# A change to a kernel

A Trainium2 kernel in raw Bass. Each change is traced through the code before it is run; then its result is given, and at the end why.

## The inputs

From the reference program:

~~~python
D_MODEL = 1024
BATCH = 1
SEQ = 256
DEPTH = 2
GRID_W = 64
CTX_LEN = 256
N_EVEN = (DEPTH + 1) // 2
N_ODD = DEPTH // 2
DN_ALPHA = (2 * DEPTH) ** 0.25
DN_BETA = (8 * DEPTH) ** -0.25
LN_EPS = 1e-6
D_FF = 2816
HY_W = D_MODEL // 2
HY_ORDER = 2
HY_IN = (HY_ORDER + 1) * HY_W
HY_EMB = 33
HY_FO = 64
HY_TARGET = 1e-2
HY_FAST = 0.3
HY_SLOW = 1.5
RW_W = D_MODEL - HY_W
RW_N = 64
RW_H = RW_W // RW_N
RW_DECAY_LORA = 64
RW_A_LORA = 64
RW_GATE_LORA = 128
RW_GN_EPS = 64e-5
RW_IN = 3 * RW_W + 2 * RW_DECAY_LORA + 2 * RW_A_LORA + RW_GATE_LORA
EV_IN = HY_IN + RW_IN
GLA_H = 4
GLA_DK = D_MODEL // 2
GLA_DV = D_MODEL
GLA_HK = GLA_DK // GLA_H
GLA_HV = GLA_DV // GLA_H
GLA_GATE_LORA = 16
GLA_NORMALIZER = 16.0
GLA_CHUNK = 64
GLA_EPS = 1e-5
OD_IN = 2 * GLA_DK + 2 * GLA_DV + 2 * GLA_GATE_LORA
kernel_name = "hyena_rwkv7_gla_prefix_trunk"
~~~

The reference program's inputs, by name, type and shape:

~~~text
x: float32 [1, 256, 1024]
c: float32 [1, 1024]
ctx: float32 [1, 256, 1024]
c_ctx: float32 [1024]
ada_w: float32 [2, 1024, 9216]
ada_b: float32 [2, 9216]
ln_g: float32 [2, 3, 1024]
ln_b: float32 [2, 3, 1024]
ffn_wg: float32 [2, 2, 1024, 2816]
ffn_wu: float32 [2, 2, 1024, 2816]
ffn_wd: float32 [2, 2, 2816, 1024]
ev_w_in: float32 [1, 1024, 3456]
ev_w_out: float32 [1, 1024, 1024]
hy_conv_w: float32 [1, 3, 1536]
hy_conv_b: float32 [1, 1536]
hy_f_w1: float32 [1, 33, 64]
hy_f_b1: float32 [1, 64]
hy_f_freq1: float32 [1, 64]
hy_f_w2: float32 [1, 64, 64]
hy_f_b2: float32 [1, 64]
hy_f_freq2: float32 [1, 64]
hy_f_w3: float32 [1, 64, 2048]
hy_skip: float32 [1, 2, 512]
rw_mu: float32 [1, 1920]
rw_w0: float32 [1, 2, 512]
rw_w_up: float32 [1, 2, 64, 512]
rw_a0: float32 [1, 2, 512]
rw_a_up: float32 [1, 2, 64, 512]
rw_g_up: float32 [1, 128, 512]
rw_k_k: float32 [1, 512]
rw_k_a: float32 [1, 512]
rw_r_k: float32 [1, 8, 64]
rw_gn_g: float32 [1, 512]
rw_gn_b: float32 [1, 512]
od_w_in: float32 [1, 1024, 3104]
od_w_out: float32 [1, 1024, 1024]
gla_g_up: float32 [1, 2, 16, 512]
gla_g_b: float32 [1, 2, 512]
gla_norm_g: float32 [1, 256]
~~~

## The kernel

This version passes the check below. Parts that the changes do not touch are left out, as marked.

~~~python
import math
from contextlib import ExitStack
import numpy as np
import concourse.bass as bass
from concourse import mybir
F32 = mybir.dt.float32
F32R = mybir.dt.float32r
U8 = mybir.dt.uint8
ALU = mybir.AluOpType
ACT = mybir.ActivationFunctionType
P = 128
D = 1024
KT = D // P
SEG = 256
NT = 2 * SEG
DEPTH = 2
F = 2816
FT = F // P
GRID_W = 64
ROWS = SEG // GRID_W
ALPHA = (2 * DEPTH) ** 0.25
LN_EPS = 1e-6
HW = 512
CT = HW // P
ZT = 27
HY_EMB, HY_FO = 33, 64
GN_EPS = 64e-5
GLA_EPS = 1e-5
GLA_N = 16.0
HK, HV = 128, 256
DECAY = math.exp(-0.5)
R = 2
PIECE = 1024
PIECES = 4
EVEN_PIECES = [4] * 6 + [3]
ODD_PIECES = [4, 1, 4, 4, 4, 4, 4]
FA = 12
SLOT = 4096
SUBS = 3 * DEPTH
Z_RING = 6
ARENA = 45568
LEVELS = 7
AC = 384
AN = 3 * D // AC
ADA_IN = {0: (1, 2), 2: (3, 4), 3: (5, None)}
ADA_AFTER = ((2, 3, 4, 5, 6, 7, 8, 9), (1, 2, 3, 4, 5, 6, 7, 8))
ADA_START = (40448, 0, 3072, 6144, 9216, 12288, 18688, 21760)
PAR = {}
def _columns():
    at = 0
# ... lines 51 to 53 left out
    at = P
# ... lines 55 to 57 left out
    at = 2 * P
# ... lines 59 to 63 left out
M_UP, M_LO, M_STRICT, M_GLA = 0, LEVELS, 2 * LEVELS, 2 * LEVELS + 4
def constants():
    i = np.arange(P)
    row, col = i[:, None], i[None, :]
# ... lines 68 to 73 left out
    same = row // 64 == col // 64
# ... lines 75 to 103 left out
NMASK = 2 * LEVELS + 6
def _round_bits(x, bits):
    e = math.floor(math.log2(abs(x)))
    s = 2.0 ** (bits - 1 - e)
    return math.floor(x * s) / s
TWO_PI = 2 * math.pi
PI_A = _round_bits(TWO_PI, 10)
PI_B = _round_bits(TWO_PI - PI_A, 11)
PI_C = TWO_PI - PI_A - PI_B
MAGIC = 1.5 * 2.0 ** 23
# ... lines 114 to 134 left out
def program(nc, A, K, out):
    chunks, piece0, arrival, holder = plan()
    with ExitStack() as ctx:
        def sb(name, n, dt=F32, parts=P):
            return ctx.enter_context(nc.sbuf_tensor(name, [parts, n], dt))
# ... lines 140 to 157 left out
        def rounded(name, at, n):
            return nc.alloc_sbuf_tensor_at(name, [P, n], F32R, offset=base + 4 * at)
# ... lines 160 to 167 left out
        psum = ctx.enter_context(nc.psum_tensor("psum", [P, 8, 512], F32))
# ... lines 169 to 178 left out
        bank = [psum[:, b, :] for b in range(8)]
# ... lines 180 to 183 left out
        def S(name):
            if name not in sems:
                sems[name] = ctx.enter_context(nc.semaphore(name))
            return sems[name]
        def col(name, i=0):
            return par[:, PAR[name] + i:PAR[name] + i + 1]
        def slot(n):
            return arena[:, (n % R) * SLOT:(n % R + 1) * SLOT]
        def split_hi(q):
            return w_hi[:, (q % PIECES) * PIECE:(q % PIECES + 1) * PIECE]
        def split_lo(q):
            return w_lo[:, (q % PIECES) * PIECE:(q % PIECES + 1) * PIECE]
        SPAN = 2 * (AN - 1) + 32
        scp = rs[:, 0:KT * SPAN]
        def ada_buf(g, c):
            at = 36864 if g else ADA_START[c]
            return arena[:, at:at + KT * AC].rearrange("p (k n) -> p k n", k=KT)
        def ada_rows(g):
            at = 36864 + KT * AC if g else 24832
            return arena[:, at:at + AC]
        def ada_bank(g):
            return bank[4 if g else 2]
        class Count:
            n = 0
            def step(self):
                self.n += 1
                return 1
# ... lines 211 to 248 left out
        state = arena[:, 42496:43008].rearrange("p (d c v) -> p d c v", d=2, c=CT)
        gate, kk = arena[:, 43008:45056], arena[:, 16384:18432]
        ar = arena[:, 0:4096].rearrange("p (d c e a t) -> p d c e a t", d=2, c=CT, e=2, a=2)
        bk = arena[:, 18432:20480].rearrange("p (d c a t) -> p d c a t", d=2, c=CT, a=2)
        bkt = arena[:, 4096:6144].rearrange("p (d a c) -> p d a c", d=2, a=2)
        nm = arena[:, 6144:10240].rearrange("p (d h a t) -> p d h a t", d=2, h=4, a=4)
        tu = arena[:, 10240:12288].rearrange("p (d a h t) -> p d a h t", d=2, a=2, h=4)
        zs = arena[:, 12288:13312].rearrange("p (d h t) -> p d h t", d=2, h=4)
        xs = arena[:, 13312:14336].rearrange("p (d a h v) -> p d a h v", d=2, a=2, h=4)
        vt = arena[:, 14336:16384].rearrange("p (b c) -> p b c", b=4)
        decays = [[arena[:, 38912 + 512 * i:39424 + 512 * i].rearrange("p (c t) -> p c t", c=CT) for i in range(3)],
                  [at.rearrange("p (c t) -> p c t", c=CT) for at in (tmp[:, 0:512], tmp[:, 512:1024],
# ... lines 261 to 263 left out
        def blocks(ap, m, which):
            lead = " ".join("abc"[:len(ap.shape) - 2])
            return ap.rearrange(f"p {lead} (g s m) -> p {lead} g s m", s=2, m=m)[(slice(None),) * (len(ap.shape)) + (which,)]
        def packed(ap, m):
            return ap.rearrange("p (g m) -> p g m", m=m)
# ... lines 269 to 290 left out
        def piece_at(phase, g, q):
            if phase == "odd_in" and q >= 4:
                return chunks[phase, g][1 + (q - 1) // 4 if q > 4 else 1], (q - 5) % 4 if q > 4 else 0
            return chunks[phase, g][q // 4], q % 4
        def piece_src(phase, g, q):
            n, at = piece_at(phase, g, q)
            s_ = slot(n)
            if phase.startswith("up"):
                return s_.rearrange("p (a k f) -> p a k f", a=2, k=KT)[:, at % 2, :, (at // 2) * P:(at // 2 + 1) * P]
            if phase.startswith("down"):
                return s_[:, at * D:(at + 1) * D]
            if phase == "odd_in" and q == 4:
                return s_[:, 0:KT * P].rearrange("p (k n) -> p k n", k=KT)
            cols = 384 if phase == "even_in" and q >= 24 else 512
            v_ = s_[:, 0:KT * cols].rearrange("p (k n) -> p k n", k=KT)
            if phase == "odd_in" and 9 <= q < 17:
                return v_[:, (at % 2) * 4:(at % 2 + 1) * 4, (at // 2) * 256:(at // 2 + 1) * 256]
            return v_[:, :, at * P:(at + 1) * P]
        def piece_shape(buf, src):
            if len(src.shape) == 2:
                return buf
            return buf.rearrange("p (k n) -> p k n", k=src.shape[1])
        def chunk_of(d, j):
            return j if d == 0 else j ^ 1
        def n_bank(d, cc, q):
            return (2, 3, 4, 5)[2 * cc + q] if d == 0 else (0, 1, 6, 7)[2 * cc + q]
        XCHUNK = lambda d, n: n if d == 0 else 3 - n
        def segments(g):
            return (0, 1) if g < 4 else (1,)
        U_BASE = [KT * (g + (g > 1) + (g > 4)) for g in range(SUBS)]
        FFN = (0, 2, 3, 5)
        LAST = 4
        def tile_at(g, p):
            return (KT - 1 - p, KT - 1 - p) if g in FFN else (p, (3 - p) % KT)
        def stat_banks(g):
            return [bank[tile_at(g, p)[1]] for p in range(3)]
        stat_sum = arena[:, 39936:40448]
        def when_freed():
            at, downs = [], 0
            for g in range(SUBS):
                if g in FFN:
                    f = FFN.index(g)
                    for t0, t1 in ((0, FA), (FA, FT)):
                        at += [(name, FT * f + t + 1) for t in range(t0, t1) for name in ("gate_mm", "gu_ready")]
                        n = t1 - t0
                        last = LAST if t0 else 1
                        at += [("split_used", downs + i + 1) for i in range(n - last)]
# ... lines 338 to 351 left out
        def _(sp):
            def free(n):
                if holder[n]:
                    sp.wait_ge(S("chunk_split"), holder[n])
            def load_ada(g, c):
                w = A["ada_w"][g // 3].rearrange("(k p) n -> p k n", p=P)
                if g and (g, c) != (1, 0):
                    sp.wait_ge(S("ada_used"), AN * g + c)
                at = 3 * D * (g % 3) + AC * c
                sp.dma_start(ada_buf(g, c), w[:, :, at:at + AC]).then_inc(S(f"ada_in{c}"), 16)
            def load_up(phase, g, c0, c):
                l, i = g // 3, (g % 3) // 2
                n = chunks[phase, g][c]
                dst = slot(n).rearrange("p (a k f) -> p a k f", a=2, k=KT)
                free(n)
                for a_, w in enumerate((A["ffn_wg"], A["ffn_wu"])):
                    sp.dma_start(dst[:, a_], w[l, i].rearrange("(k p) f -> p k f", p=P)
                                 [:, :, (c0 + c) * 256:(c0 + c + 1) * 256]).then_inc(S(f"slot{n % R}"), 16)
            def load_down(phase, g, k0, k1, c):
                wd = A["ffn_wd"][g // 3, (g % 3) // 2].rearrange("(k p) d -> p k d", p=P)
                n, k = chunks[phase, g][c], k0 + 4 * c
                m = min(4, k1 - k)
                free(n)
                sp.dma_start(slot(n)[:, 0:m * D].rearrange("p (k d) -> p k d", k=m),
                             wd[:, k:k + m, :]).then_inc(S(f"slot{n % R}"), 16)
            def load_cols(phase, g, w, blocks_, c0=0):
                v = w.rearrange("(k p) n -> p k n", p=P)
                for c, (at, m) in enumerate(blocks_, c0):
                    n = chunks[phase, g][c]
                    free(n)
                    sp.dma_start(slot(n)[:, 0:KT * m].rearrange("p (k n) -> p k n", k=KT),
                                 v[:, :, at:at + m]).then_inc(S(f"slot{n % R}"), 16)
# ... lines 384 to 427 left out
            EVEN = [(512 * c, min(512, ZT * P - 512 * c)) for c in range(7)]
            ODD = [(512, 512), (2048, 128), (0, 512), (1024, 512), (1536, 512), (2080, 512), (2592, 512)]
# ... lines 430 to 455 left out
        def _(act):
            def load(name, dst, src):
                act.dma_start(dst, src).then_inc(S(name), 16)
            load("ld_ident", ident[:, :], K["k_ident"])
            l0 = [("ada_b", 0, 72, A["ada_b"][0:1].rearrange("l (t p) -> (l t) p", p=P), 0),
# ... lines 461 to 504 left out
            def ada_out(g):
                act.wait_ge(S("ada_used"), AN * (g + 1))
                act.activation(ada_rows(g), ada_bank(g)[:, 0:AC], ACT.Copy).then_inc(S("ada_row"), 1)
            def hi(phase, g, q):
                n, pc, src = piece_at(phase, g, q)[0], piece0[phase, g] + q, piece_src(phase, g, q)
                act.wait_ge(S(f"slot{n % R}"), arrival[n])
                if pc >= PIECES:
                    act.wait_ge(S(freed[pc - PIECES][0]), freed[pc - PIECES][1])
                else:
                    act.wait_ge(S("ada_used"), 6)
                act.activation(piece_shape(split_hi(pc), src), src, ACT.Copy).then_inc(S("hi_done"), 1)
            def first_pieces(g, from_, to):
                phase = "even_in" if g == 1 else "odd_in" if g == 4 else "up_a"
                for q in range(from_, to):
                    hi(phase, g, q)
            def filter_out(o):
                act.wait_ge(S("filt_dft"), o + 1)
                for i, b in ((0, 0), (1, 1), (2, 3), (3, 4), (4, 0)):
                    act.activation(kf[:, o, i], bank[b], ACT.Copy).then_inc(S("kf_done"), 1)
                act.wait_ge(S("kf_done"), 6 * o + 5)
                act.activation(kf[0:1, o, 4], bank[5][0:1], ACT.Copy).then_inc(S("kf_done"), 1)
# ... lines 526 to 546 left out
            def h_affine(g):
                T0 = 0 if g < 4 else SEG
                for k in range(KT):
                    act.wait_ge(S("normed"), KT * g + k + 1)
                    act.activation(hv[:, k, T0:NT], hv[:, k, T0:NT], ACT.Identity, scale=col("ln_g", 8 * g + k),
                                   bias=col("ln_b", 8 * g + k)).then_inc(S("h_ready"), 1)
            def ffn_silu(g):
                f = FFN.index(g)
                TN = NT if g < 5 else SEG
                def silu(t):
                    jf = t % 2
                    act.wait_ge(S("gu_ready"), FT * f + t + 1)
                    if FT * f + t >= 2:
                        act.wait_ge(S("hid"), FT * f + t - 1)
                    act.activation(tmp[:, jf * NT:jf * NT + TN], bank[2 * jf][:, 0:TN], ACT.Silu)\
                       .then_inc(S("silu"), 1)
# ... lines 563 to 595 left out
            def out_hi(g, src, k, TN):
                act.activation(uhv[:, k, 0:TN], src[:, 0:TN], ACT.Copy).then_inc(S("u_hi"), 1)
            def even_mixer():
# ... lines 599 to 601 left out
                def turned(n):
                    if n == 0:
                        act.wait_ge(S("chunk_split"), chunks["even_in", 1][5] + 1)
                    act.wait_ge(S("hy_turned"), n + 1)
                    act.activation((vtok, x1tok)[n % 2][:, n // 2], bank[Z_RING + n % 2], ACT.Copy).then_inc(S("vtok"), 1)
# ... lines 607 to 640 left out
                for b in range(4):
                    act.wait_ge(S("v_turned"), b + 1)
                    act.activation(vt[:, b], bank[4 + b], ACT.Copy).then_inc(S("vt"), 1)
                def decays_of(j):
                    for d in range(2):
# ... lines 646 to 666 left out
                for j in range(4):
                    for hf in range(2):
# ... lines 669 to 671 left out
                        for lv in range(1, LEVELS):
                            m = 1 << lv
                            for d in range(2):
                                act.wait_ge(S("z_mm"), 2 * (LEVELS * gi + lv) + d + 1)
                                act.activation(blocks(zs[:, d].rearrange("p h t -> p (h t)"), m, d),
                                               blocks(bank[d], m, d), ACT.Copy).then_inc(S("zs"), 1)
                            if hf == 0 and lv in (2, 4):
                                d = lv // 2 - 1
                                for q in range(2):
                                    act.wait_ge(S("bk_turned"), 4 * j + 2 * d + q + 1)
                                    act.activation(bkt[:, d, q], bank[6 + q], ACT.Copy).then_inc(S("bkt"), 1)
                        for d in range(2):
                            act.wait_ge(S("x_mm"), 2 * gi + d + 1)
                            for q in range(2):
                                dst = xs[:, d, 0].rearrange("p (c q) v -> p q c v", q=2)[:, q]
                                ins = act.activation(dst, bank[2 * d + q][:, 0:128].rearrange("p (c v) -> p c v", c=2),
                                                     ACT.Copy)
                            ins.then_inc(S("xs"), 1)
                act.wait_ge(S("state_new"), 16)
                for k in range(CT):
# ... lines 692 to 795 left out
        def _(pe):
            def mm(dst, w, x, first_, last):
                return pe.matmul(dst, w, x, start=first_, stop=last, skip_group_check=True)
            pe.wait_ge(S("ld_ident"), 16)
# ... lines 800 to 804 left out
            for k in range(KT):
# ... lines 806 to 810 left out
                ins.then_inc(S("tok_turned"), 1)
            def mm3(dst, wh, wl, xh, xl, first_, last):
                mm(dst, wh, xh, first_, False)
                mm(dst, wh, xl, False, False)
                return mm(dst, wl, xh, False, last)
# ... lines 816 to 831 left out
            def ada_turn(g):
                pe.wait_ge(S("ada_row"), g + 1)
                for t in range(AC // P):
                    at = AC + 2 * AN * t
                    ins = mm(ada_bank(g)[:, at:at + 2 * AN], ada_rows(g)[:, t * P:(t + 1) * P], sel[:, :], True, True)
                ins.then_inc(S("ada_turned"), 1)
            def ada(g, c):
                pe.wait_ge(S(f"ada_in{c}"), 16 * (g + 1))
                w = ada_buf(g, c)
                for k in range(KT):
                    at, lo = 32 * (k % 4), SPAN * k + 2 * (AN - 1 - c)
                    ins = mm(ada_bank(g)[at:at + 32, 0:AC], scp[:, lo:lo + 32], w[:, k],
                             c == 0 and k < 4, c == AN - 1 and k >= 4)
                ins.then_inc(S("ada_used"), 1)
            def taps_of(o):
                pe.wait_ge(S("taps_free"), o + 1)
                for dr in range(2):
                    for a in range(2):
                        ins = mm(bank[4 + 2 * dr + a], h2[:, a * P:(a + 1) * P],
                                 w3[:, (2 * o + dr) * HW:(2 * o + dr + 1) * HW], True, True)
                ins.then_inc(S("filt_taps"), 1)
            def response_of(o):
                pe.wait_ge(S("taps"), o + 1)
                if o:
                    pe.wait_ge(S("kf_done"), 6 * o)
                for a in range(2):
                    st, en = a == 0, a == 1
                    mm(bank[0], dft[:, a, 0:P], taps[:, 0, a], st, en)
                    mm(bank[1], dft[:, a, P:2 * P], taps[:, 0, a], st, en)
                    mm(bank[3], sin0[:, a], tap_m[:, a], st, en)
                    mm(bank[4], dft[:, a, 3 * P:4 * P], tap_m[:, a], st, en)
                    ins = mm(bank[5][0:1], dft[:, a, 2 * P:2 * P + 1], taps[:, 0, a], st, en)
                ins.then_inc(S("filt_dft"), 1)
            pe.wait_ge(S("h_ready"), KT)
            pe.wait_ge(S("ld_filt"), 16 * 12)
            mm(bank[6][0:HY_FO, 0:SEG], fw1, zT, True, True).then_inc(S("filt_mm"), 1)
            pe.wait_ge(S("sc_ready"), 1)
            ada(0, 0)
            ada(0, 1)
            pe.wait_ge(S("sin_done"), 1)
            mm(bank[7][0:HY_FO, 0:SEG], fw2, h1, True, True).then_inc(S("filt_mm"), 1)
            ada(0, 2)
            ada(0, 3)
# ... lines 875 to 947 left out
            def first_mean(g):
                T0, TN = (0, NT) if g < 4 else (SEG, SEG)
                pe.wait_ge(S("resid"), KT * g + 1)
                mm(stat_banks(g)[0][:, 0:TN], mean_w[:, :], hv[:, tile_at(g, 0)[0], T0:NT], True, True)\
                    .then_inc(S("first_mean"), 1)
            def norm(g):
                TN = NT if g < 4 else SEG
                pe.wait_ge(S("summed"), (KT - 1) * (g + 1))
                mm(stat_banks(g)[1][:, 0:TN], mean_w[:, :], stat_sum[:, 0:TN], True, True).then_inc(S("mean"), 1)
                pe.wait_ge(S("sq_summed"), (KT - 1) * (g + 1))
                mm(stat_banks(g)[2][:, 0:TN], mean_w[:, :], rs[:, 0:TN], True, True).then_inc(S("mean_sq"), 1)
            def project_out(g, phase, TN):
                for i in range(KT):
# ... lines 961 to 972 left out
            def even_mixer():
# ... lines 974 to 1020 left out
                for q in range(20):
                    if q >= 8:
                        pe.wait_ge(S("lora_out"), q - 7)
                    d, c = q // 4, q % 4
                    lo = 64 * (d % 2)
                    if q < 16:
                        w = (w_up if q < 8 else a_up)[lo:lo + 64, c * P:(c + 1) * P]
                        x = bigt[lo:lo + 64, 24 if q < 8 else 25]
                    else:
                        w, x = g_up[:, c * P:(c + 1) * P], bigt[:, 26]
                    mm(bank[q % 8], w, x, True, True).then_inc(S("lora_psum"), 1)
                pe.wait_ge(S("lora_out"), 20)
                pe.wait_ge(S("kk_sq"), 1)
                for i in range(4):
                    mm(bank[i], blk[:, :], prep[:, i * NT:(i + 1) * NT], True, True).then_inc(S("kk_sum"), 1)
                for b in range(4):
                    for c in range(CT):
                        ins = pe.transpose(bank[4 + b][:, c * P:(c + 1) * P], zv[:, c * NT + b * P:c * NT + (b + 1) * P],
                                           ident[:, :])
                    ins.then_inc(S("v_turned"), 1)
                pe.wait_ge(S("bonus_in"), 1)
                pe.wait_ge(S("kk_norm"), 4)
                for i in range(4):
                    mm(bank[i], blk[:, :], bonus[:, i * NT:(i + 1) * NT], True, True).then_inc(S("bonus_sum"), 1)
                pe.wait_ge(S("vt"), 4)
                pe.wait_ge(S("prepared"), 1)
                pe.wait_ge(S("zeroed"), 1)
                for j in range(4):
                    for hf in range(2):
                        gi = 2 * j + hf
                        for d in range(2):
                            if hf == 0:
                                pe.wait_ge(S("slots"), 2 * j + d + 1)
                                pe.wait_ge(S("slots_r"), 2 * j + d + 1)
                            if d and gi:
                                pe.wait_ge(S("o_add"), 4 * gi)
                                pe.wait_ge(S("state_new"), 2 * gi)
                            for cc in range(2):
                                for q in range(2):
                                    mm(bank[n_bank(d, cc, q)], bk[:, d, 2 * hf + cc, q],
                                       ar[:, d, 2 * hf + cc].rearrange("p e a t -> p (e a t)"), True, True)\
                                        .then_inc(S("n_mm"), 1)
                        for lv in range(LEVELS):
                            m = 1 << lv
                            for d in range(2):
                                if lv == 0:
                                    pe.wait_ge(S("n_done"), 8 * gi + 8)
                                else:
                                    pe.wait_ge(S("tu"), (2 * (gi * LEVELS + lv - 1) + d + 1) * 2)
                                for hh in range(4):
                                    ins = mm(bank[d][:, hh * P:(hh + 1) * P], nm[:, d, hh, 0],
                                             ident[:, :] if lv == 0 else tu[:, d, 0, hh], True, True)
                                ins.then_inc(S("z_mm"), 1)
                            if lv == 0:
                                continue
                            for d in range(2):
                                pe.wait_ge(S("zs"), 2 * (gi * (LEVELS - 1) + lv - 1) + d + 1)
                                if lv < LEVELS - 1:
                                    for hh in range(4):
                                        mm(bank[2 + d][:, hh * P:(hh + 1) * P], tu[:, d, 1, hh], zs[:, d, hh], True, True)
                                for hh in range(4):
                                    ins = mm(bank[4 + d][:, hh * P:(hh + 1) * P], zs[:, d, hh], tu[:, d, 1, hh], True, True)
                                ins.then_inc(S("d_mm"), 1)
                            if hf == 0 and lv in (1, 3):
                                d = lv // 2
                                if d:
                                    pe.wait_ge(S("bkt"), 4 * j + 2)
                                for q in range(2):
                                    for c in range(CT):
                                        ins = pe.transpose(bank[6 + q][:, c * P:(c + 1) * P], bk[:, d, c, q],
                                                           ident[:, :])
                                    ins.then_inc(S("bk_turned"), 1)
                        vcol = lambda hh: (4 * hf + hh) * 64
                        for d in range(2):
                            pe.wait_ge(S("tu"), 2 * LEVELS * 2 * (gi + 1))
                            ch = chunk_of(d, j)
                            if hf == 0 and d == 0:
                                pe.wait_ge(S("state_in"), 2 * (j + 1))
                            for hh in range(4):
                                c = 2 * hf + hh // 2
                                dst = bank[2 * d + hh % 2][:, (hh // 2) * 64:(hh // 2 + 1) * 64]
                                mm(dst, ar[:, d, c, hh % 2, 0], state[:, d, c], True, False)
                                ins = mm(dst, nm[:, d, hh, 2], vt[:, ch, vcol(hh):vcol(hh) + 64], False, True)
                            ins.then_inc(S("x_mm"), 1)
                        for d in range(2):
                            pe.wait_ge(S("xs"), 2 * gi + d + 1)
                            for hh in range(4):
                                ins = mm(bank[4 + d][:, hh * 64:(hh + 1) * 64], tu[:, d, 1, hh], xs[:, d, 0, hh],
                                         True, True)
                            ins.then_inc(S("sa_mm"), 1)
                        pe.wait_ge(S("bkt"), 4 * (j + 1))
                        for d in range(2):
                            pe.wait_ge(S("sa"), 2 * gi + d + 1)
                            ch = chunk_of(d, j)
                            for hh in range(4):
                                c, lo = 2 * hf + hh // 2, 64 * (hh % 2)
                                v = vt[:, ch, vcol(hh):vcol(hh) + 64]
                                dst = bank[6 + hh % 2][lo:lo + 64, (2 * d + hh // 2) * P:(2 * d + hh // 2 + 1) * P]
                                mm(dst, xs[:, d, 1, hh], nm[:, d, hh, 1], True, False)
                                mm(dst, v, nm[:, d, hh, 3], False, False)
                                mm(dst, state[:, d, c], ar[:, d, c, hh % 2, 1], False, True)
                                dst = bank[d][lo:lo + 64, (hh // 2) * 64:(hh // 2 + 1) * 64]
                                mm(dst, bkt[:, d, 0, vcol(hh):vcol(hh) + 64], xs[:, d, 1, hh], True, False)
                                ins = mm(dst, bkt[:, d, 1, vcol(hh):vcol(hh) + 64], v, False, True)
                            ins.then_inc(S("os_mm"), 1)
                pe.wait_ge(S("o_add"), 32)
                pe.wait_ge(S("state_new"), 16)
                for i in range(4):
                    mm(bank[i], blk[:, :], oacc[:, i * NT:(i + 1) * NT], True, True).then_inc(S("gn_mean"), 1)
                for i in range(4):
                    pe.wait_ge(S("gn_sq"), i + 1)
                    mm(bank[4 + i], blk[:, :], gn_sq[:, i * NT:(i + 1) * NT], True, True).then_inc(S("gn_var"), 1)
                project_out(1, "even_out", NT)
            def odd_mixer():
                first_pair(4, "odd_in", bank[0:2], slice(0, NT), ("z1_psum", "z1_psum"))
                for i, (q, kind, j) in enumerate(OD_TILES):
                    if i < 2:
                        continue
                    pc = piece0["odd_in", 4] + q
                    pe.wait_ge(S("lo_done"), pc + 1)
                    if i >= 8:
                        pe.wait_ge(S("z1_done"), i - 7)
                    views = [(split_hi(pc + n), split_lo(pc + n)) for n in range(2 if kind == "v" else 1)]
                    kn = KT // len(views)
                    views = [tuple(w.rearrange("p (k n) -> p k n", k=kn) for w in pair) for pair in views]
                    for k in range(KT):
# ... lines 1147 to 1150 left out
                        if kind == "v":
                            tok = slice((j % 4) * P, (j % 4 + 1) * P)
                            ins = mm3(bank[i % 8][:, 0:SEG], uhv[:, k, tok], ulv[:, k, tok], wh, wl, st, en)
                        elif kind in ("k", "gd"):
# ... lines 1155 to 1160 left out
                for q in range(8):
                    mm(bank[q], gup[:, q // 4, (q % 4) * P:(q % 4 + 1) * P], ggd, True, True)\
                        .then_inc(S("lg_psum"), 1)
                pe.wait_ge(S("kout"), 1)
# ... lines 1165 to 1239 left out
        def _(ve):
# ... lines 1241 to 1267 left out
            def pad_silu():
                sc2 = scp.rearrange("p (k m) -> p k m", m=SPAN)
                ve.memset(scp, 0.0).then_inc(S("ve_steps"), v.step())
                ve.wait_ge(S("ve_steps"), v.n)
                ve.tensor_copy(sc2[:, :, 2 * AN - 1], sgc[:, 0:8]).then_inc(S("ve_steps"), v.step())
                ve.tensor_copy(sc2[:, :, 2 * AN - 2], sgc[:, 8:16]).then_inc(S("ve_steps"), v.step())
                ve.wait_ge(S("ve_steps"), v.n)
                ve.sem_inc(S("sc_ready"), 1)
# ... lines 1276 to 1332 left out
            def u_low(g, k):
                T0 = 0 if g < 5 else SEG
                ve.wait_ge(S("u_hi"), U_BASE[g] + k + 1)
                ve.tensor_tensor(ulv[:, k, T0:NT], uv[:, k, T0:NT], uhf[:, k, T0:NT], ALU.subtract).then_inc(S("u_lo"), 1)
            def out_lo(g, src, k, TN):
                ve.wait_ge(S("u_hi"), U_BASE[g] + KT + k + 1)
                ve.tensor_tensor(ulv[:, k, 0:TN], src[:, 0:TN], uhf[:, k, 0:TN], ALU.subtract).then_inc(S("u_lo"), 1)
            def ffn_gate(g):
                f = FFN.index(g)
                TN = NT if g < 5 else SEG
# ... lines 1343 to 1370 left out
            def norm(g):
# ... lines 1372 to 1374 left out
                def resid(p):
                    k, b = tile_at(g, p)
                    ve.wait_ge(S("y_done"), KT * g + p + 1)
                    for s in segments(g):
                        lo = s * SEG if g < 4 else 0
                        ins = ve.scalar_tensor_tensor(out=hs[:, k, s], in0=bank[b][:, lo:lo + SEG],
                                                      scalar=modv[:, 24 * (g % 3) + 16 + k, s:s + 1], in1=hs[:, k, s],
                                                      op0=ALU.mult, op1=ALU.add)
                    ins.then_inc(S("resid"), 1)
                def shifted(p):
                    ve.wait_ge(S("resid"), KT * g + p + 1)
                    ve.wait_ge(S("first_out"), g + 1)
                    if p == 2:
                        ve.wait_ge(S("sq"), (KT + 1) * g + 1)
                    if p >= 3:
                        ve.wait_ge(S("sq_summed"), (KT - 1) * g + p - 2)
                    ve.scalar_tensor_tensor(out=pair[p % 2], in0=first_, scalar=-8.0, in1=hv[:, tile_at(g, p)[0], T0:NT],
                                            op0=ALU.mult, op1=ALU.add).then_inc(S("shifted"), 1)
                def add_square(p):
                    ve.wait_ge(S("sq"), (KT + 1) * g + p + 1)
                    if p > 1:
                        ve.wait_ge(S("sq_summed"), (KT - 1) * g + p - 1)
                    ve.tensor_tensor(rs[:, 0:TN], rs[:, 0:TN], pair[p % 2], ALU.add).then_inc(S("sq_summed"), 1)
# ... lines 1398 to 1423 left out
                def centre(k):
                    ve.tensor_tensor(uv[:, k, T0:NT], hv[:, k, T0:NT], mean, ALU.subtract).then_inc(S("centred"), 1)
# ... lines 1426 to 1428 left out
                for k in range(KT):
# ... lines 1430 to 1432 left out
                    if g == 2:
                        turn = lambda ap: ap.rearrange("p (r c) -> p r c", r=ROWS)
                        ve.tensor_tensor(hs[:, k, 0], us[:, k, 0], rs[:, 0:SEG], ALU.mult)
                        ve.tensor_tensor(hs[:, k, 1].rearrange("p (c r) -> p r c", r=ROWS), turn(us[:, k, 1]),
                                         turn(rs[:, SEG:NT]), ALU.mult).then_inc(S("normed"), 1)
                    else:
                        ve.tensor_tensor(hv[:, k, T0:NT], uv[:, k, T0:NT], rs[:, 0:TN], ALU.mult).then_inc(S("normed"), 1)
# ... lines 1440 to 1444 left out
            def even_mixer():
# ... lines 1446 to 1512 left out
                ve.sem_inc(S("sums"), 1)
# ... lines 1514 to 1518 left out
                for d in range(2):
                    for c in range(CT):
                        dst = tile_of(kd[0] if d == 0 else kd1_factor, c)
                        ve.tensor_scalar(dst, tile_of(aa[d], c), col("k_a", c), small[:, 20 + c:21 + c],
                                         ALU.mult, ALU.add).then_inc(S("ve_steps"), v.step())
                ve.wait_ge(S("ve_steps"), v.n)
# ... lines 1525 to 1543 left out
                ve.sem_inc(S("prepared"), 1)
                chunk = lambda ap, ch: three(ap)[:, :, ch * P:(ch + 1) * P]
                def slots_of(j, d):
                    ch = chunk_of(d, j)
                    ve.wait_ge(S("exped"), 2 * j + d + 1)
                    recv, read, key = decays[d]
                    for e in range(2):
                        hp = slice(64 * e, 64 * e + 64)
                        ve.scalar_tensor_tensor(out=ar[hp, d, :, e, 0], in0=chunk(kk, ch)[hp], scalar=-1.0,
                                                in1=recv[hp], op0=ALU.mult, op1=ALU.mult)\
                            .then_inc(S("ve_steps"), v.step())
                    ve.tensor_tensor(bk[:, d, :, 1], chunk(kd[d], ch), key, ALU.mult).then_inc(S("ve_steps"), v.step())
                    ve.tensor_tensor(bk[:, d, :, 0], chunk(aa[d], ch), key, ALU.mult).then_inc(S("ve_steps"), v.step())
                    ve.wait_ge(S("ve_steps"), v.n)
                    ve.sem_inc(S("slots"), 1)
                def scale_state(j, d):
                    ed = edec[:, d, :, chunk_of(d, j)].unsqueeze(2).to_broadcast([P, CT, 64])
                    ve.tensor_tensor(state[:, d], state[:, d], ed, ALU.mult).then_inc(S("state_in"), 1)
                ve.wait_ge(S("edec"), 1)
                for d in range(2):
                    slots_of(0, d)
                    scale_state(0, d)
                ve.wait_ge(S("zeroed"), 1)
                for j in range(4):
                    for hf in range(2):
                        gi = 2 * j + hf
                        for d in range(2):
                            mk = maskv[:, M_STRICT + 2 * d:M_STRICT + 2 * d + 2].rearrange("p m t -> p (m t)")\
                                .unsqueeze(1).to_broadcast([P, 2, 2 * P])
                            for cc in range(2):
                                for q in range(2):
                                    ve.wait_ge(S("n_mm"), 8 * gi + 4 * d + 2 * cc + q + 1)
                                    ve.copy_predicated(nm[:, d, 2 * cc:2 * cc + 2, 2 * q:2 * q + 2]
                                                       .rearrange("p h a t -> p h (a t)"), mk,
                                                       bank[n_bank(d, cc, q)].rearrange("p (b t) -> p b t", b=2))\
                                        .then_inc(S("n_done"), 1)
                        for lv in range(LEVELS):
                            m = 1 << lv
                            for d in range(2):
                                um, tm = (M_UP, M_LO) if d == 0 else (M_LO, M_UP)
                                mask = lambda k, which: blocks(maskv[:, k + lv], m, which).unsqueeze(1)\
                                    .to_broadcast([P, 4, 64 // m, m])
                                wide = lambda ap, which: blocks(ap.rearrange("p (h t) -> p h t", h=4), m, which)
                                if lv == 0:
                                    ve.wait_ge(S("z_mm"), 2 * LEVELS * gi + d + 1)
                                    ve.wait_ge(S("tu_reset"), 2 * gi + d + 1)
                                    if d == 0:
                                        ve.wait_ge(S("n_done"), 8 * (gi + 1))
                                    tsrc = wide(bank[d], d)
                                    usrc = blocks(nm[:, d, :, 0], m, 1 - d)
                                else:
                                    ve.wait_ge(S("d_mm"), 2 * (gi * (LEVELS - 1) + lv - 1) + d + 1)
                                    tsrc = wide(bank[2 + d], d)
                                    usrc = wide(bank[4 + d], 1 - d)
                                if lv < LEVELS - 1:
                                    ve.copy_predicated(blocks(tu[:, d, 0], m, d), mask(tm, d), tsrc)\
                                        .then_inc(S("tu"), 1)
                                    ve.copy_predicated(blocks(tu[:, d, 1], m, 1 - d), mask(um, 1 - d), usrc)\
                                        .then_inc(S("tu"), 1)
                                else:
                                    ve.copy_predicated(blocks(tu[:, d, 1], m, 1 - d), mask(um, 1 - d), usrc)\
                                        .then_inc(S("tu"), 2)
                        if hf == 0:
                            ve.wait_ge(S("state_in"), 2 * (j + 1))
                        for d in range(2):
                            ve.wait_ge(S("sa_mm"), 2 * gi + d + 1)
                            ve.tensor_copy(xs[:, d, 1].rearrange("p h v -> p (h v)"), bank[4 + d][:, 0:256])\
                                .then_inc(S("sa"), 1)
                        ve.wait_ge(S("os_mm"), 2 * gi + 2)
                        for d in range(2):
                            st = state[:, d, 2 * hf:2 * hf + 2]
                            ve.tensor_tensor(st, st, bank[d][:, 0:128].rearrange("p (c v) -> p c v", c=2), ALU.add)\
                                .then_inc(S("ve_steps"), v.step())
                        ve.wait_ge(S("ve_steps"), v.n)
                        for d in range(2):
                            st = state[:, d, 2 * hf:2 * hf + 2]
                            ed = edec[:, d, 2 * hf:2 * hf + 2, chunk_of(d, j)].unsqueeze(2).to_broadcast([P, 2, 64])
                            ve.tensor_tensor(st, st, ed, ALU.mult).then_inc(S("state_new"), 1)
                        if hf and j < 3:
                            slots_of(j + 1, 0)
                        for d in range(2):
                            ch = chunk_of(d, j)
                            for q in range(2):
                                lo = 64 * q
                                dst = three(oacc)[lo:lo + 64, 2 * hf:2 * hf + 2, ch * P:(ch + 1) * P]
                                src = bank[6 + q][lo:lo + 64, 2 * d * P:2 * (d + 1) * P]\
                                    .rearrange("p (c t) -> p c t", c=2)
                                if j % 2 == 0:
                                    ve.tensor_copy(dst, src).then_inc(S("o_add"), 1)
                                else:
                                    ve.tensor_tensor(dst, dst, src, ALU.add).then_inc(S("o_add"), 1)
                        if hf and j < 3:
                            slots_of(j + 1, 1)
# ... lines 1637 to 1772 left out
        def _(pool):
            def remainder(phase, g, q):
                pc, src = piece0[phase, g] + q, piece_src(phase, g, q)
                pool.wait_ge(S("hi_done"), pc + 1)
                pool.tensor_tensor(piece_shape(split_lo(pc), src), src, piece_shape(split_hi(pc).bitcast(F32), src),
                                   ALU.subtract).then_inc(S("lo_done"), 1)
                return pc
            def remainders(phase, g, sizes, q=0):
                for count in sizes:
                    for _ in range(count):
                        pc = remainder(phase, g, q)
                        q += 1
                    pool.wait_ge(S("lo_done"), pc + 1)
                    pool.sem_inc(S("chunk_split"), 1)
            def first_phase(g):
                return "even_in" if g == 1 else "odd_in" if g == 4 else "up_a"
# ... lines 1789 to 1801 left out
            def recurrence_resets():
# ... lines 1803 to 1830 left out
                for gi in range(8):
                    j = gi // 2
                    if gi % 2 == 0:
                        for d in range(2):
# ... lines 1835 to 1838 left out
                            for e in range(2):
# ... lines 1840 to 1844 left out
                                pool.tensor_tensor(ar[hp, d, :, e, 1], three(zr)[hp, :, ch * P:(ch + 1) * P],
                                                   decays[d][1][hp], ALU.mult).then_inc(S("readers"), 1)
                            pool.wait_ge(S("readers"), 4 * j + 2 * d + 2)
                            pool.sem_inc(S("slots_r"), 1)
                    if gi:
                        pool.wait_ge(S("sa_mm"), 2 * gi)
                    for d in range(2):
                        pool.tensor_copy(tu[:, d].rearrange("p a h t -> p (a h) t"),
# ... lines 1853 to 1875 left out
OD_TILES = ([(j, "k", j) for j in range(4)] + [(4, "gd", 0)] + [(5 + j, "q", j) for j in range(4)]
            + [(9 + 2 * (j // 4), "v", j) for j in range(16)] + [(17 + j, "og", j) for j in range(8)])
OD_PIECES = 25
def kernel(**inputs):
# ... lines 1880 to 1883 left out
    for name, value in inputs.items():
        arr = np.ascontiguousarray(value)
        arrays["in_" + name] = arr
        A[name] = nc.dram_tensor("in_" + name, arr.shape, mybir.dt.from_np(arr.dtype), kind="ExternalInput").ap()
    for name, arr in constants().items():
        arrays[name] = arr
        K[name] = nc.dram_tensor(name, arr.shape, mybir.dt.from_np(arr.dtype), kind="ExternalInput").ap()
    out = nc.dram_tensor("out", (1, SEG, D), F32, kind="ExternalOutput").ap()
# ... lines 1892 to 1895 left out
~~~

## The check

Each version is built for the chip and then run in the instruction-level simulator with its race detector on. The run must end, and the outputs must be finite and agree with the reference within bounds. A version can fail by a data race, a semaphore race, a deadlock, NaN or inf, wrong values, a read of memory that it has not written, or a refusal by the build. The simulator fills memory that was never written with NaN and refuses most reads of bytes that still belong to an earlier tile. The race detector takes semaphore waits and drains, with what follows from them, as order. Queue order serves between TensorE's matmuls and transposes, except in the row-tile case below; on another engine it does not order a compute instruction's write after an earlier compute instruction's read, whatever the distance. It also counts as data races, when nothing orders them, two engines on one PSUM bank and 32-partition quadrant, reads included; two matmuls from different row tiles of one tiling mode into one bank and quadrant; and two Pool instructions in which different Q7 cores both read or both write the same 16 partitions, the cores being counted from each operand's start partition. A wait on an engine's compute instruction covers its earlier compute instructions. Most reads of SBUF or PSUM bytes last written under another tensor's name are refused, padding included.

## Change 1, to the kernel above

~~~diff
--- before.py
+++ after.py
@@ -1056,10 +1056,13 @@
                                 pe.wait_ge(S("o_add"), 4 * gi)
                                 pe.wait_ge(S("state_new"), 2 * gi)
                             for cc in range(2):
-                                for q in range(2):
-                                    mm(bank[n_bank(d, cc, q)], bk[:, d, 2 * hf + cc, q],
-                                       ar[:, d, 2 * hf + cc].rearrange("p e a t -> p (e a t)"), True, True)\
-                                        .then_inc(S("n_mm"), 1)
+                                for turn in range(2):
+                                    for e in range(2):
+                                        hp, q = slice(64 * e, 64 * e + 64), e ^ turn
+                                        ins = mm(bank[n_bank(d, cc, q)][:, 2 * P * e:2 * P * (e + 1)],
+                                                 bk[hp, d, 2 * hf + cc, q],
+                                                 ar[hp, d, 2 * hf + cc, e].rearrange("p a t -> p (a t)"), True, True)
+                                ins.then_inc(S("n_mm"), 2)
                         for lv in range(LEVELS):
                             m = 1 << lv
                             for d in range(2):
@@ -1112,16 +1115,22 @@
                         for d in range(2):
                             pe.wait_ge(S("sa"), 2 * gi + d + 1)
                             ch = chunk_of(d, j)
-                            for hh in range(4):
-                                c, lo = 2 * hf + hh // 2, 64 * (hh % 2)
-                                v = vt[:, ch, vcol(hh):vcol(hh) + 64]
-                                dst = bank[6 + hh % 2][lo:lo + 64, (2 * d + hh // 2) * P:(2 * d + hh // 2 + 1) * P]
-                                mm(dst, xs[:, d, 1, hh], nm[:, d, hh, 1], True, False)
-                                mm(dst, v, nm[:, d, hh, 3], False, False)
-                                mm(dst, state[:, d, c], ar[:, d, c, hh % 2, 1], False, True)
-                                dst = bank[d][lo:lo + 64, (hh // 2) * 64:(hh // 2 + 1) * 64]
-                                mm(dst, bkt[:, d, 0, vcol(hh):vcol(hh) + 64], xs[:, d, 1, hh], True, False)
-                                ins = mm(dst, bkt[:, d, 1, vcol(hh):vcol(hh) + 64], v, False, True)
+                            for cc in range(2):
+                                c = 2 * hf + cc
+                                heads = [(2 * cc + e, slice(64 * e, 64 * e + 64), bank[6 + e]) for e in range(2)]
+                                v = [vt[:, ch, vcol(hh):vcol(hh) + 64] for hh, _, _ in heads]
+                                out = [b[hp, (2 * d + cc) * P:(2 * d + cc + 1) * P] for _, hp, b in heads]
+                                new = [bank[d][hp, cc * 64:(cc + 1) * 64] for _, hp, _ in heads]
+                                for hh, _, _ in heads:
+                                    mm(out[hh % 2], xs[:, d, 1, hh], nm[:, d, hh, 1], True, False)
+                                for hh, _, _ in heads:
+                                    mm(out[hh % 2], v[hh % 2], nm[:, d, hh, 3], False, False)
+                                for hh, _, _ in heads:
+                                    mm(out[hh % 2], state[:, d, c], ar[:, d, c, hh % 2, 1], False, True)
+                                for hh, _, _ in heads:
+                                    mm(new[hh % 2], bkt[:, d, 0, vcol(hh):vcol(hh) + 64], xs[:, d, 1, hh], True, False)
+                                for hh, _, _ in heads:
+                                    ins = mm(new[hh % 2], bkt[:, d, 1, vcol(hh):vcol(hh) + 64], v[hh % 2], False, True)
                             ins.then_inc(S("os_mm"), 1)
                 pe.wait_ge(S("o_add"), 32)
                 pe.wait_ge(S("state_new"), 16)
~~~

### Trace

1. The hunks.
- Hunk 1 (TensorE, `n_mm` matmuls): each 128-row, 512-column matmul into `bank[n_bank(d, cc, q)]` becomes two 64-row, 256-column matmuls. Operands are `bk[hp, ...]` and `ar[hp, ..., e]`, with `q = e ^ turn`. `n_mm` now rises by 2 once per `cc`, on the last of four matmuls, where it rose by 1 per `q`.
- Hunk 2 (TensorE, `os_mm` matmuls): the five matmuls per head are interleaved over the two heads of a pair. It touches banks 6, 7 and `bank[d]`, and binds new locals `v`, `out`, `new`, `heads`, `c`. `os_mm` still rises by 1 per `d`.

2. Hunk 1, shapes and values. `ar` is `p d c e a t` with d=2, c=4, e=2, a=2, so t = 4096/32 = 128. `ar[hp, d, c, e]` flattens to [64, 256], contiguous. `bk` has t = 2048/16 = 128, so `bk[hp, d, c, q]` is [64, 128]. The output is [128, 256] at columns 256e to 256e+255, inside one bank.
Both operands start at partition 64e, a legal row position. The output starts at partition 0.
Do the sums match? The old matmul contracted 128 partitions for the columns of half e. The printed writers are `out=ar[hp, d, :, e, 0]` on VectorE and `ar[hp, d, :, e, 1]` on Pool, and they fill only the partitions of half e. The opposite half is not written by any printed line; `pe.wait_ge(S("zeroed"), 1)` precedes the loop, and its producer is left out. The new matmul reads a subset of the old bytes, exactly those the printed writers produce. The reader `bank[n_bank(d, cc, q)].rearrange("p (b t) -> p b t", b=2)` maps b to e, the same columns as before.

3. Hunk 1, written-bits. Every matmul has `True, True`. The second one into a bank clears the bank's bits. The Trainium skill, "PSUM — Partial Sum Buffer", states that such a clear leaves the data in place. The first 256 columns survive, and nothing accumulates onto them before VectorE reads.

4. Hunk 1, semaphore `n_mm`. VectorE waits for `8 * gi + 4 * d + 2 * cc + q + 1`.
- gi=0: the counter goes 2, 4 (d=0), then 6, 8 (d=1). Waits 1 and 2 are met at 2, waits 3 and 4 at 4, and so on.
- gi=3: it starts at 24 and goes 26, 28, 30, 32, against waits 25 to 32.
- gi=7: 58, 60, 62, 64, against waits 57 to 64.
Can different increments meet an odd wait? All increments come from TensorE matmuls in program order, so wait 1 is first met by the increment of cc=0. The same pattern stands in `.then_inc(S("tu"), 2)`, but the closing fact is the single ordered producer. The increment sits on the fourth matmul, and under the check a wait on it covers the three earlier ones. Both banks of that `cc` are complete when VectorE reads either. No wait was removed, and the totals are unchanged, so no hang arises here.

5. Hunk 1, row tiles. Run gi=0, d=0, cc=0, where `n_bank` gives bank 2 for q=0 and bank 3 for q=1:
- turn 0, e=0: q=0, rows 0-63, bank 2, columns 0-255.
- turn 0, e=1: q=1, rows 64-127, bank 3, columns 256-511.
- turn 1, e=0: q=1, rows 0-63, bank 3, columns 0-255.
- turn 1, e=1: q=0, rows 64-127, bank 2, columns 256-511.
All four have 64 contraction rows and 128 output partitions, so they share one tiling mode and write all four quadrants. Bank 3 is written by row tile 64 and, in the very next instruction, by row tile 0. Bank 2 is written by row tile 0 and three instructions later by row tile 64.
What orders these pairs? No `wait_ge` and no drain stands between the four `mm` calls. The only `then_inc` follows the fourth, and TensorE never waits on `n_mm`. Only queue order is left, and the check excludes it across row tiles.
The Trainium skill, "PSUM — Partial Sum Buffer", says different row tiles may not use one bank at the same time and that software must synchronise them. It also says disjoint columns in one bank and quadrant do not avoid a collision. The `e ^ turn` swap separates banks within a turn only. The seam between turn 0 and turn 1 puts both row tiles on bank 3 back to back.
The pattern repeats: d=1, cc=0 uses banks 0 and 1; gi=7, d=1, cc=1 uses banks 6 and 7, with bank 7 hit by rows 64-127 and then rows 0-63.
For comparison, the 64-row matmuls of the LoRA loop send each `q` to `bank[q % 8]`. Bank b gets q=b and q=b+8 with the same `lo`, and `lora_out` is waited on between them. That loop never creates this pair. Hunk 1 does, on the first trip: two matmuls from different row tiles of one tiling mode into one bank and quadrant, unordered.

6. Hunk 2, accumulation. For d=0, cc=0: `out[0]` is bank 6, partitions 0-63, columns 0-127, and `out[1]` is bank 7, partitions 64-127, same columns. These match the old `dst` for hh=0 and 1. The two open groups sit in different banks.
`new[0]` is bank d partitions 0-63 and `new[1]` is bank d partitions 64-127. Does the second start clear the first group's bits? The first covers quadrants 0-1, the second quadrants 2-3. A start clears only the quadrants it writes, so both groups add correctly. For cc=1 the starts come after the cc=0 groups have finished.
`hh % 2` equals e because hh = 2cc + e. All operands span 128 contraction rows, so these are column tiles of one row tile, and queue order serves. `os_mm` sits on the last matmul issued for each `d`, as before.

7. Hunk 2, names. `out = [...]` is bound inside the TensorE `even_mixer`, so it is local there and the `out` parameter of `program` stays intact. Lines 974 to 1020 are left out, so any earlier use of `out` or `new` in that function cannot be seen; the printed part has none. `v` was already local in this function.

8. Weighing. Shapes, values, semaphore counts and hunk 2 close. One fault remains, in step 5: row tiles 64 and 0 write bank 3, and row tiles 0 and 64 write bank 2, with nothing but queue order between them. It holds on every schedule and is met at gi=0, d=0, cc=0, before any changed line of hunk 2 runs. A refusal at build time is not indicated by any printed line, since the tile positions are legal. The race detector is expected to stop the run with a PSUM bank conflict between TensorE row tiles.

Verdict before the run: it fails with a data race (chance of passing: 7 in 100).

### Result

The version failed with a data race.

~~~text
PsumBankConflict: PSUM bank conflict (core 0): PE WRITE(psum) and the earlier PE WRITE(psum) both use PSUM bank 3, partitions 0-31, and nothing orders them: the earlier instruction is PE instruction #2659 and engine PE is only synchronized with PE instructions through #2657. PSUM collision: two Tensor Engine matmuls from different row tiles (stationary operands at SBUF partitions 64 and 0, tiling mode 64x128) write the same PSUM bank quadrant (partitions 0-127 and 0-127) without ordering. The PE array runs different row tiles of one tiling mode concurrently; on trn2 this is NRT error 1004 (PSUM_COLLISION) at 4 or more fp32 columns per matmul and silently wrong sums at 1-2 columns.
Prior Instruction I-5794 :  PE Matmult out=[dt.float32@psum_set+1792:[[4096, 128], [1, 256]]] in=[dt.float32@arena_set+2916608:[[45568, 64], [1, 256]], dt.float32@arena_set+2934912:[[45568, 64], [1, 128]]] start_tensor_calc=True stop_tensor_calc=True tile_size=(64, 128) tile_position=(64, 0) 
Current Instruction I-5795 :  PE Matmult out=[dt.float32@psum_set+1536:[[4096, 128], [1, 256]]] in=[dt.float32@arena_set:[[45568, 64], [1, 256]], dt.float32@arena_set+18560:[[45568, 64], [1, 128]]] start_tensor_calc=True stop_tensor_calc=True tile_size=(64, 128) tile_position=(0, 0) 
~~~

## Trying a fix

Step 5 found this fault: earlier I-5794 is its turn 0, e=1 matmul on row tile 64, current I-5795 its turn 1, e=0 matmul on row tile 0, both in bank 3. Choosing the bank by `e` gives each bank one row tile; VectorE's unpacking must follow.

~~~diff
--- before.py
+++ after.py
@@ -1060,5 +1060,5 @@
                                     for e in range(2):
                                         hp, q = slice(64 * e, 64 * e + 64), e ^ turn
-                                        ins = mm(bank[n_bank(d, cc, q)][:, 2 * P * e:2 * P * (e + 1)],
+                                        ins = mm(bank[n_bank(d, cc, e)][:, 2 * P * q:2 * P * (q + 1)],
                                                  bk[hp, d, 2 * hf + cc, q],
                                                  ar[hp, d, 2 * hf + cc, e].rearrange("p a t -> p (a t)"), True, True)
@@ -1583,6 +1583,6 @@
                                 for q in range(2):
                                     ve.wait_ge(S("n_mm"), 8 * gi + 4 * d + 2 * cc + q + 1)
-                                    ve.copy_predicated(nm[:, d, 2 * cc:2 * cc + 2, 2 * q:2 * q + 2]
-                                                       .rearrange("p h a t -> p h (a t)"), mk,
+                                    ve.copy_predicated(nm[:, d, 2 * cc + q].rearrange("p a t -> p (a t)")
+                                                       .rearrange("p (b t) -> p b t", b=2), mk,
                                                        bank[n_bank(d, cc, q)].rearrange("p (b t) -> p b t", b=2))\
                                         .then_inc(S("n_done"), 1)
~~~

For each `d` and `cc`, one bank takes only rows 0-63 and the other only rows 64-127, so queue order serves in both. A bank now holds one head, with `q` choosing its 256-column half; VectorE copies both halves into that head's four `nm` blocks under the same mask. Counts and bank lifetimes stay unchanged. The remaining risk is the two-step reshape, a fault hidden in hunk 2, or a left-out reader that relies on partial `n_done` counts. Chance of passing: 88 in 100.

The patched version passed the check.

The run confirms that one row tile per bank removes the conflict and that `nm` keeps its values in the simulator; the patched version was not run on a chip. The patch cures the fault. It keeps all 64-row matmuls and adds no wait. Each `n_done` step now delivers four blocks of one head, where it gave two blocks of two heads. Hunk 2 passed with it, but no run tested it alone.

## Why change 1 failed

Rule, from the message and the Trainium skill, "PSUM — Partial Sum Buffer": matmuls from different row tiles of one tiling mode must not write one bank and quadrant without synchronisation. Before the change each of these matmuls spanned all 128 rows, so a bank met only one row tile and queue order served.

A chip would be harmed: the skill page and the message give error 1004 from 4 fp32 columns, and these matmuls write 256 (not run on a chip).

The trace in hindsight. Step 5 decided it and holds, down to the bank and the order of the row tiles.

Step 2 is false in "The opposite half is not written by any printed line": `ar` is `arena[:, 0:4096]`, which is also `slot(n)` for even n, and the printed `sp.dma_start(slot(n)...)` loads write it on all 128 partitions.

Step 2 also rested on left-out lines: the producer of `zeroed` and Pool's `hp`. Step 7 rested on the unprinted start of `even_mixer`. The failing run stopped before the `os_mm` matmuls. The patched version keeps the 64-row contraction and leaves hunk 2 as it was, so its pass supports the sums of step 2 and the outcome of steps 6 and 7, in the simulator only. It also keeps the rise of `n_mm` by 2 and the odd waits, which supports step 4. The comparison there with `tu` does not carry, since every printed wait on `tu` is for an even count. Step 1 is wrong to list `v` and `c` as new locals, because the old loop already bound both.

To carry over. When matmuls use different row tiles of one tiling mode, list the bank, quadrants and row tile of each one up to the next TensorE wait or drain that covers the earlier matmuls. Two row tiles listed on one bank and quadrant can collide, even at disjoint columns and with the banks alternated within a turn.
